# A change to a kernel

A Trainium2 kernel in Tile for eight cores. Each change is traced through the code before it is run; then its result is given, and at the end why.

## The inputs

From the reference program:

~~~python
D_MODEL = 1024
BATCH = 1
SEQ = 256
DEPTH = 2
HEAD_DIM = 64
FOX_HEADS = 8
SB_HEADS = 8
DIFF_HEADS = 4
DIFF_VDIM = 2 * HEAD_DIM
FOX_WIDTH = FOX_HEADS * HEAD_DIM
SB_WIDTH = SB_HEADS * HEAD_DIM
DIFF_QK_WIDTH = DIFF_HEADS * 2 * HEAD_DIM
DIFF_V_WIDTH = DIFF_HEADS * DIFF_VDIM
BRANCH_WIDTH = 512
N_BRANCHES = 3
Q_BLOCK = 128
FFN_DIM = 3584
N_EXPERTS = 8
TOP_K = 2
RMS_EPS = 1e-6
ALIBI_MAX_BIAS = 8.0
N_DENSE = (DEPTH + 1) // 2
N_MOE = DEPTH // 2
SPLIT_SIZES = (FOX_WIDTH, FOX_WIDTH, FOX_WIDTH, FOX_HEADS,
               SB_WIDTH, SB_WIDTH, SB_WIDTH,
               DIFF_QK_WIDTH, DIFF_QK_WIDTH, DIFF_V_WIDTH,
               N_BRANCHES * D_MODEL)
IN_DIM = sum(SPLIT_SIZES)
kernel_name = 'hybrid_fox_stickbreak_diffattn_moe_block'
_drawn_inputs = setup_float32
def setup_float32(seed: int = 0) -> dict:
    key = jax.random.key(0)
    ks = jax.random.split(key, 20)
    f32 = jnp.float32
    def nrm(k, shape, s):
        return jax.random.normal(k, shape, f32) * s
    return {
        'x': nrm(ks[0], (BATCH, SEQ, D_MODEL), 1.0),
        'c': nrm(ks[1], (BATCH, D_MODEL), 1.0),
        'w_ada': nrm(ks[2], (DEPTH, 2, D_MODEL, 3 * D_MODEL), D_MODEL ** -0.5),
        'b_ada': nrm(ks[3], (DEPTH, 2, 3 * D_MODEL), 0.01),
        'norm_g': 1.0 + nrm(ks[4], (DEPTH, 4, D_MODEL), 0.02),
        'w_in': nrm(ks[5], (DEPTH, D_MODEL, IN_DIM), D_MODEL ** -0.5),
        'fox_f_bias': 2.0 + nrm(ks[6], (DEPTH, FOX_HEADS), 0.5),
        'diff_lambda': nrm(ks[7], (DEPTH, 4, HEAD_DIM), 0.1),
        'diff_subln_g': 1.0 + nrm(ks[8], (DEPTH, DIFF_VDIM), 0.02),
        'w_branch': nrm(ks[9], (DEPTH, N_BRANCHES, BRANCH_WIDTH, D_MODEL), BRANCH_WIDTH ** -0.5),
        'w_out': nrm(ks[10], (DEPTH, D_MODEL, D_MODEL), D_MODEL ** -0.5),
        'ffn_w_gate': nrm(ks[11], (N_DENSE, D_MODEL, FFN_DIM), D_MODEL ** -0.5),
        'ffn_w_up': nrm(ks[12], (N_DENSE, D_MODEL, FFN_DIM), D_MODEL ** -0.5),
        'ffn_w_down': nrm(ks[13], (N_DENSE, FFN_DIM, D_MODEL), FFN_DIM ** -0.5),
        'moe_router': nrm(ks[14], (N_MOE, D_MODEL, N_EXPERTS), D_MODEL ** -0.5),
        'moe_w_gate': nrm(ks[15], (N_MOE, N_EXPERTS, D_MODEL, FFN_DIM), D_MODEL ** -0.5),
        'moe_w_up': nrm(ks[16], (N_MOE, N_EXPERTS, D_MODEL, FFN_DIM), D_MODEL ** -0.5),
        'moe_w_down': nrm(ks[17], (N_MOE, N_EXPERTS, FFN_DIM, D_MODEL), FFN_DIM ** -0.5),
    }
def setup_float32(seed=0):
    import zlib
    import numpy as np
    out = dict(_drawn_inputs(seed))
    spreads = {}
    factors = {}
    for name, (base, spread) in spreads.items():
        noise = np.random.default_rng([zlib.crc32(name.encode()), seed]).standard_normal(out[name].shape)
        drawn = base * np.exp(spread * noise) if base else spread * noise
        out[name] = __import__('jax').numpy.asarray(drawn.astype(out[name].dtype))
    for name, factor in factors.items():
        out[name] = (out[name] * factor).astype(out[name].dtype)
    return out
def setup_inputs():
    return {k: jnp.asarray(v).astype(jnp.bfloat16) for k, v in setup_float32(0).items()}
~~~

## The kernel

This version passes the check below. Parts that the changes do not touch are left out, as marked.

~~~python
import math
from concourse import mybir
import concourse.bass as bass
from concourse.masks import make_identity
from concourse.dve_ops import TENSOR_MUL_SAT
BF = mybir.dt.bfloat16
HF = mybir.dt.float16
F32 = mybir.dt.float32
AF = mybir.ActivationFunctionType
OP = mybir.AluOpType
AX = mybir.AxisListType
C8 = ("core_a", "core_b", "hbm")
G = [list(range(8))]
D = 1024
S = 256
NEG = -60000.0
FMAX = 3.4028234663852886e38
I32 = mybir.dt.int32
U32 = mybir.dt.uint32
ET = mybir.EngineType
def input_shard_spec():
    return {
# ... lines 23 to 33 left out
def kernel(tc, ins, outs):
# ... lines 35 to 39 left out
    LIMIT = 3.3
    def wload(o, i):
# ... lines 42 to 47 left out
        for q in range(len(last) - 1, -1, -1):
            if tot + last[q][1] > LIMIT:
                tc.add_manual_dep(ins_.ins, last[q][0].ins.name,
                                  mybir.DependencyInfo(mybir.DependencyClass.Sync, mybir.DependencyReason.DATA), reason="pace")
                break
            tot += last[q][1]
        last.append((ins_, cost))
        return ins_
    def after(a, b):
        tc.add_manual_dep(a.ins, b.ins.name,
                          mybir.DependencyInfo(mybir.DependencyClass.NoSync, mybir.DependencyReason.DATA), reason="order")
    PE, ACT, DVE = nc.tensor, nc.scalar, nc.vector
    WA, WB, WC = 8, 10, 4
    act = ACT.activation
    def table(f):
        ACT.preload_act_table(f)
    def exp_table():
        ACT.preload_act_table_set("natural_log_exp_and_others")
    with tc.sbuf_pool(name="const", bufs=1) as cp, tc.sbuf_pool(name="wgt", bufs=1) as wp, \
            tc.sbuf_pool(name="act", bufs=1) as ap, tc.sbuf_pool(name="sm", bufs=1) as sp, \
            tc.psum_pool(name="ps", bufs=1) as pp, \
            tc.manual_schedule(engines={ET.PE, ET.Activation, ET.DVE}):
        crow = cp.tile([8, 128], BF, name="crow")
        ACT.dma_start(out=crow[:], in_=ins["c"].rearrange("o (k p) -> (o k) p", p=128))
        prow = cp.tile([128, 128], BF, name="prow")
# ... lines 73 to 76 left out
        dlam = sp.tile([128, 2, 4, 64], BF, name="dlam", tag="spz")
        rout = cp.tile([128, 8, 8], BF, name="rout")
        exp_table()
        x_sb = ap.tile([128, 2, D], BF, name="x_sb", tag="yr")
        wload(x_sb[:, 0], ins["x"][0].rearrange("(t p) d -> p t d", p=128)[:, 0])
        def slot(nm):
            return wp.tile([128, 12032], BF, name=nm, tag="big", bufs=6)
        wada = {}
        slots = {n: slot(n) for n in ("adas", "mix0", "ffnf", "mix1", "ffnm0", "ffnm1")}
        adas = slots["adas"]
        wada00 = ap.tile([128, 3072], BF, name="wada00", tag="gm")
        def load_ada(l, h):
            i = 2 * l + h - 1
            t = (adas[:, 3072 * i:3072 * i + 3072] if i >= 0 else wada00[:]).rearrange("p (k f) -> p k f", k=8)
            src = ins["w_ada"][l, h].rearrange("(k p) f -> p k f", p=128)
            for q in range(4):
                wload(t[:, 2 * q:2 * q + 2], src[:, 2 * q:2 * q + 2])
            wada[l, h] = t
# ... lines 95 to 97 left out
        xo = ap.tile([32, D], BF, name="xo", tag="at")
        fb = cp.tile([128, 2], BF, name="fb")
        for l in range(2):
            nc.sync.dma_start(out=fb[:, l:l + 1], in_=ins["fox_f_bias"][l, bass.ds(pid_sp, 1)].unsqueeze(0).broadcast_to([128, 1]))
        identb = cp.tile([128, 128], BF, name="identb")
        make_identity(nc, identb[:])
        ident = cp.tile([128, 128], HF, name="ident")
        make_identity(nc, ident[:])
        def const(name, dt, v, n=128):
            t = cp.tile([128, n], dt, name=name)
            DVE.memset(t[:], v)
            return t
        def sel(t, step, op, fill, base, cm):
            nc.gpsimd.affine_select(out=t[:], in_=t[:], pattern=[[step, t.shape[-1]]], compare_op=op, fill=fill, base=base, channel_multiplier=cm)
# ... lines 112 to 121 left out
        big = ap.tile([128, 384], F32, name="big", tag="az")
        DVE.memset(big[:], 0.0)
        sgs = [ap.tile([128, 256], BF, name=f"sgs{i}") for i in range(2)]
        ats = [ap.tile([128, 256], BF, name=f"ats{i}") for i in range(4)]
# ... lines 126 to 129 left out
        sl = ap.tile([128, 4, 256], F32, name="sl", tag="oe")
        nc.gpsimd.iota(sl[:, 0, :], pattern=[[1, 256]], base=0, channel_multiplier=0, allow_small_or_imprecise_dtypes=True)
        sel(pctri, 1, OP.is_ge, 0.0, 0, -1)
        sel(cmask, -1, OP.is_ge, NEG, 0, 1)
# ... lines 134 to 136 left out
        iota = cp.tile([128, 512], HF, name="iota")
        nc.gpsimd.iota(iota[:], pattern=[[1, 512]], base=1, channel_multiplier=0, allow_small_or_imprecise_dtypes=True)
        iota8 = cp.tile([128, 8], F32, name="iota8")
        nc.gpsimd.iota(iota8[:], pattern=[[1, 8]], base=0, channel_multiplier=0, allow_small_or_imprecise_dtypes=True)
        def warm(n, w=512, bank=0):
            if n:
                t = pp.tile([128, 512], F32, name="warm", tag=f"bank{bank}")
                for _ in range(n):
                    PE.matmul(t[:, 0:w], ident[:], iotaz[:, 0:w], start=True, stop=True)
        W = {}
        def load_mixer(l):
            wi = ins["w_in"][l].rearrange("(k p) f -> p k f", p=128)
            hdp = pid_sp // 2
            sl_ = slots[f"mix{l}"]
            o = [0]
            def part(n, k):
                o[0] += n
                return sl_[:, o[0] - n:o[0]].rearrange("p (k f) -> p k f", k=k)
            t2 = part(3072, 8)
            t1 = part(3072, 8)
            t3 = part(3072, 8)
            tb = part(1024, 8)
            tb2 = part(512, 4)
            to = part(1024, 1)[:, 0, :]
            tf = part(8, 8)
            wload(tf, wi[:, :, bass.ds(pid_sp + 1536, 1)])
            def dpart(j, b):
                for q in range(2):
                    wload(t2[:, 4 * q:4 * q + 4, 128 * j:128 * j + 128], wi[:, 4 * q:4 * q + 4, bass.ds(hdp * 128 + b, 128)])
            def hpart(j, b):
                wload(t1[:, :, 64 * j:64 * j + 64], wi[:, :, bass.ds(pid_sp * 64 + b, 64)])
            dpart(0, 3080)
            dpart(1, 3592)
            for j, b in enumerate([0, 1544, 512, 2056]):
                hpart(j, b)
            dpart(2, 4104)
            hpart(4, 1024)
            hpart(5, 2568)
            for j in range(3):
                for q in range(2):
                    wload(t3[:, 4 * q:4 * q + 4, 128 * j:128 * j + 128], wi[:, 4 * q:4 * q + 4, bass.ds(pid_sp * 128 + 4616 + 1024 * j, 128)])
            wload(tb[0:64], ins["w_branch"][l, 0].rearrange("(r p) f -> p r f", p=64))
            wload(tb[64:128], ins["w_branch"][l, 1].rearrange("(r p) f -> p r f", p=64))
            wload(tb2, ins["w_branch"][l, 2].rearrange("(r p) f -> p r f", p=128))
            wload(to, ins["w_out"][l])
            W[l] = (t1, t2, tf, t3, tb, tb2, to)
        def gcol(j, f):
            return 128 * f + 512 * j
        def load_ffn(gsrc, usrc, dsrc, nm):
            sl_ = slots.pop(f"ffn{nm}", None) or slot(f"ffn{nm}")
            t = sl_[:, 0:7168].rearrange("p (k f) -> p k f", k=8)
            g = gsrc.rearrange("(k p) f -> p k f", p=128)
            u = usrc.rearrange("(k p) f -> p k f", p=128)
            for q in range(4):
                wload(t[:, 2 * q:2 * q + 2, 0:448], g[:, 2 * q:2 * q + 2, :])
                wload(t[:, 2 * q:2 * q + 2, 512:896], u[:, 2 * q:2 * q + 2, 0:384])
            wload(t[:, :, 448:512], u[:, :, 384:448])
            d = sl_[:, 7168:7168 + 4096].rearrange("p (k f) -> p k f", k=4)
            ds_ = dsrc[0:384].rearrange("(k p) f -> p k f", p=128)
            for q in range(3):
                wload(d[:, q:q + 1, :], ds_[:, q:q + 1, :])
            if nm == "f":
                wload(d[64:128, 3, :], dsrc[384:448, :])
            else:
                wload(d[:, 3, :], dsrc[320:448, :])
            return t, d
# ... lines 203 to 207 left out
        pc_ = pp.tile([128, 1024], BF, name="ppar", tag="bank5")
        PE.transpose(pc_[:, 0:8], crow[:], identb[0:8, 0:8])
        c_sb = cp.tile([128, 8], F32, name="c_sb")
        DVE.tensor_copy(c_sb[:], pc_[:, 0:8])
        cs = cp.tile([128, 8], F32, name="cs")
# ... lines 213 to 216 left out
        csil = cp.tile([128, 8, 2], BF, name="csil")
        DVE.tensor_copy(csil[:, :, 0], cs[:])
        DVE.tensor_tensor(csil[:, :, 1], cs[:], csil[:, :, 0], op=OP.subtract)
        ppar2 = pp.tile([128, 1024], BF, name="ppar2", tag="bank6")
        PE.transpose(ppar2[:, 0:128], prow[:], identb[:])
        par = cp.tile([128, 128], F32, name="par")
# ... lines 223 to 226 left out
        identf = cp.tile([8, 8], F32, name="identf")
        DVE.tensor_copy(identf[:], ident[0:8, 0:8])
        iotaz = cp.tile([128, 512], BF, name="iotaz")
        DVE.memset(iotaz[:], 0.0)
        def ada_mm(ps, i, l, h):
            w = wada[l, h]
            for t in range(3):
                for k in range(8):
                    PE.matmul(ps[:, 6 * i + 2 * t:6 * i + 2 * t + 2], w[:, k, 128 * t:128 * t + 128], csil[:, k, :], start=(k == 0), stop=(k == 7))
        def exchange(*parts):
            dsts = [p[0] for p in parts]
            with tc.collective(replica_groups=G, shared_outs=dsts, sems=len(parts)) as cc:
                sems = list(cc.sems)
                inc = [cc.remote_dma_broadcast_einops(d, s_, remote_sem=r, **{kind: pat}) for (d, s_, kind, pat), r in zip(parts, sems)]
                for d, r, n in zip(dsts, sems, inc):
                    cc.wait_inc(r, n, acquire=[d])
        def gather(dst, src, pattern):
            exchange((dst, src, "repeat", pattern))
        mods = {}
        ss = cp.tile([128, 2], F32, name="ss")
        rs0 = cp.tile([128, 2], F32, name="rs0")
        junk = ap.tile([128, D], F32, name="junk", tag="hev", bufs=2)
        xh = ap.tile([128, 2, D], HF, name="xh", tag="yb")
        def x_hat(t):
            act(junk[:], x_sb[:, t, :], AF.Square, accum_out=ss[:, t:t + 1])
            act(rs0[:, t:t + 1], ss[:, t:t + 1], AF.Ln, scale=1.0 / D, bias=eps[:])
            act(rs0[:, t:t + 1], rs0[:, t:t + 1], AF.Exp, scale=-0.5)
            DVE.tensor_scalar_mul(xh[:, t, :], x_sb[:, t, :], rs0[:, t:t + 1])
        x_hat(0)
        psa = pp.tile([128, 512], F32, name="ada00", tag="bank7")
        ada_mm(psa, 0, 0, 0)
        ar = cp.tile([128, 3], F32, name="adar00")
        DVE.tensor_reduce(ar[:], psa[:, 0:6].rearrange("p (t a) -> p t a", a=2), axis=AX.X, op=OP.add)
        m0 = cp.tile([128, 3], F32, name="m0")
        DVE.tensor_tensor(m0[:], ar[:], bada[:, 0, :], op=OP.add)
        M0 = cp.tile([128, 24], F32, name="M0")
# ... lines 263 to 265 left out
        XB = [0, 0, 0, 0, 1, 1, 1, 2]
        pxt = [pp.tile([128, 4, 256], HF, name=f"xt{b}", tag=f"bank{b}") for b in range(3)]
        for t in range(2):
            for k in range(8):
                PE.transpose(pxt[XB[k]][:, k % 4, 128 * t:128 * t + 128], xh[:, t, 128 * k:128 * k + 128], ident[:])
        half = DVE.snap(pid_dve % 2)
        hd = DVE.snap(pid_dve // 2)
        for h in (3, 2, 1, 0):
            DVE.tensor_scalar_mul(sl[:, h, :], sl[:, 0, :], float(2.0 ** (-8.0 * (h + 1) / 4)))
        def prep(l, h):
            m = mods[l, h]
            A = cp.tile([128, 8], F32, name=f"A{l}{h}")
            DVE.tensor_scalar_add(A[:], m[:, 8:16], 1.0)
            DVE.tensor_tensor(A[:], A[:], gall[:, l, 2 * h, :], op=OP.mult)
            GG = cp.tile([128, 8], F32, name=f"GG{l}{h}")
            DVE.tensor_tensor(GG[:], m[:, 16:24], gall[:, l, 2 * h + 1, :], op=OP.mult)
            return A, m[:, 0:8], GG
        mp = {(0, 0): prep(0, 0)}
        nlam = cp.tile([128, 2], F32, name="nlam")
        hT = ap.tile([128, 8, S], HF, name="hT0", tag="hev", bufs=2)
        A, B, _ = mp[0, 0]
        for k in range(8):
            src = pxt[XB[k]][:, k % 4, :]
            if XB[k] != 1:
                DVE.tensor_scalar(hT[:, k, :], src, A[:, k:k + 1], B[:, k:k + 1], op0=OP.mult, op1=OP.add)
            else:
                act(hT[:, k, :], src, AF.Identity, scale=A[:, k:k + 1], bias=B[:, k:k + 1])
        mb = cp.tile([128, 256], HF, name="mb")
        DVE.tensor_tensor(mb[:], big[:, bass.ds(128 - half * 128, 256)], sl[:].rearrange("p a b -> p (a b)")[:, bass.ds(hd * 256, 256)], op=OP.add)
        nfb = cp.tile([128, 2], F32, name="nfb")
        DVE.tensor_scalar_mul(nfb[:], fb[:], -1.0)
        xT = cp.tile([128, 8, 32], F32, name="xT")
        sxx = cp.tile([128, 32], F32, name="sxx")
        msm = cp.tile([128, 3, 3], F32, name="msm")
        M3 = cp.tile([128, 3, 24], F32, name="M3")
        rout32 = cp.tile([128, 8, 8], F32, name="rout32")
        rB = cp.tile([8, 1], F32, name="rB")
        def small_setup():
            pt = pp.tile([128, 1024], BF, name="xot", tag="bank6")
            for k in range(8):
                PE.transpose(pt[:, 32 * k:32 * k + 32], xo[:, 128 * k:128 * k + 128], identb[0:32, 0:32])
            DVE.tensor_copy(xT[:].rearrange("p k t -> p (k t)"), pt[:, 0:256])
            own_squares()
            DVE.tensor_copy(rout32[:], rout[:])
        def own_squares():
            sq = sp.tile([128, 8, 32], BF, name="sqx", tag="vd")
            act(sq[:], xT[:], AF.Square)
            st = pp.tile([128, 512], F32, name="stx", tag="bank7")
            for k in range(8):
                PE.matmul(st[:, 0:32], oneD[:], sq[:, k, :], start=(k == 0), stop=(k == 7))
            DVE.tensor_copy(sxx[:], st[:, 0:32])
        LM = [(0, 1), (1, 0), (1, 1)]
        def later_mods(*which):
            n = len(which)
            a = LM.index(which[0])
            ps = pp.tile([128, 512], F32, name="adas", tag=f"bank{5 if n == 1 else 7}")
            for i, (l, h) in enumerate(which):
                ada_mm(ps, i, l, h)
            r = cp.tile([128, 3 * n], F32, name=f"adarr{n}")
            DVE.tensor_reduce(r[:], ps[:, 0:6 * n].rearrange("p (t a) -> p t a", a=2), axis=AX.X, op=OP.add)
            DVE.tensor_tensor(msm[:, a:a + n, :].rearrange("p a t -> p (a t)"), r[:], bada[:, 1 + a:1 + a + n, :].rearrange("p a t -> p (a t)"), op=OP.add)
            MM = cp.tile([128, 8, 3 * n], F32, name=f"MM{n}")
            def prepare():
                DVE.tensor_copy(M3[:, a:a + n, :].rearrange("p a (r t) -> p a r t", t=3), MM[:].rearrange("p r (a t) -> p a r t", t=3))
                for i, w in enumerate(which):
                    mods[w] = M3[:, a + i, :]
                    mp[w] = prep(*w)
            return prepare, (MM[:], msm[:, a:a + n, :].rearrange("p a t -> p (a t)"), "repeat", "R p t -> S p R t")
        def bk(v):
            return v.unsqueeze(2).broadcast_to([128, 8, 32])
        def bt(v):
            return v.unsqueeze(1).broadcast_to([128, 8, 32])
        def rsqrt_ms(o, i):
            act(o, i, AF.Ln, bias=eps[:])
            act(o, o, AF.Exp, scale=-0.5)
        def chain(yps, l, h, nxt, MM=None, warms=(0, 0)):
            y3 = yps.rearrange("p (k t) -> p k t", t=32)
            sqy = sp.tile([128, 8, 32], BF, name="sqy", tag="kT")
            act(sqy[:], y3, AF.Square)
            yg = sp.tile([128, 8, 32], F32, name="yg")
            DVE.tensor_tensor(yg[:], y3, bk(mp[l, h][2][:]), op=OP.mult)
            st = pp.tile([128, 512], F32, name="st", tag="bank7")
            for k in range(8):
                PE.matmul(st[:, 0:32], oneD[:], sqy[:, k, :], start=(k == 0), stop=(k == 7))
            r = sp.tile([128, 32], F32, name="rstd")
            if nxt is not None:
                xy = sp.tile([128, 8, 32], BF, name="xy", tag="dk")
                DVE.tensor_tensor(xy[:], xT[:], yg[:], op=OP.mult)
                sgg = sp.tile([128, 8, 32], BF, name="sgg", tag="qT")
                act(sgg[:], yg[:], AF.Square)
                st2 = pp.tile([128, 512], F32, name="st2", tag="bank1")
# ... lines 357 to 360 left out
            if nxt is None:
                rsqrt_ms(r[:], st[:, 0:32])
                DVE.tensor_tensor(yg[:], yg[:], bt(r[:]), op=OP.mult)
                xb = sp.tile([128, 8, 32], BF, name="xb", tag="dk")
# ... lines 365 to 367 left out
            xa = sp.tile([128, 8, 32], F32, name="xa")
            ya_ = sp.tile([128, 8, 32], F32, name="yga")
            A, B, _ = mp[nxt]
            DVE.tensor_tensor(xa[:], xT[:], bk(A[:]), op=OP.mult)
            DVE.tensor_tensor(ya_[:], yg[:], bk(A[:]), op=OP.mult)
            q = sp.tile([128, 32], F32, name="qs")
# ... lines 374 to 377 left out
            r2 = sp.tile([128, 32], F32, name="rstd2")
# ... lines 379 to 382 left out
            if nxt == (1, 1):
                pl = pp.tile([128, 512], F32, name="pl", tag="bank6")
                for k in range(8):
                    PE.matmul(pl[0:8, 0:32], rout32[:, k, :], xa[:, k, :], start=(k == 0), stop=(k == 7))
            hx = sp.tile([128, 8, 32], F32, name="hx", tag="yga")
            hm = sp.tile([128, 8, 32], HF, name="hm", tag="vs")
# ... lines 389 to 392 left out
            if nxt == (1, 1):
                lgo = sp.tile([8, 32], F32, name="lgo")
                DVE.tensor_tensor(lgo[:], pl[0:8, 0:32], r2[0:8, :], op=OP.mult)
                DVE.tensor_scalar_add(lgo[:], lgo[:], rB[:])
            ev = ap.tile([128, 8, S], HF, name="hev", tag="hev", bufs=2)
            parts = [(ev[:, c].rearrange("p k (r t) -> p k r t", t=32), hm[:, c], "repeat", "R p k t -> S p k R t") for c in H2]
            if nxt == (1, 1):
                lga = sp.tile([8, 8, 32], F32, name="lga")
                parts.insert(0, (lga[:], lgo[:], "repeat", "R p t -> S p R t"))
            exchange(*parts)
            DVE.tensor_tensor(yg[:], yg[:], bt(r[:]), op=OP.mult)
            DVE.tensor_tensor(xT[:], xT[:], yg[:], op=OP.add)
            if MM is not None:
                MM()
                prb = pp.tile([128, 512], F32, name="prb", tag="bank6")
                for k in range(8):
                    PE.matmul(prb[0:8, 0:1], rout32[:, k, :], M3[:, 2, k:k + 1], start=(k == 0), stop=(k == 7))
                DVE.tensor_copy(rB[:], prb[0:8, 0:1])
            if nxt == (1, 1):
                return ev, lga
            warm(warms[1])
            own_squares()
            warm(warms[0])
            return ev, lga
        def reduce_y(yacc, between=None, warms=0, wbank=0):
            yb = ap.tile([128, 8, 8, 32], HF, name="yb")
            for i in range(4):
                eng = DVE.tensor_copy if i % 2 == 0 else ACT.copy
                eng(yb[:].rearrange("p s k t -> p k s t")[:, 2 * i:2 * i + 2], yacc[i][:].rearrange("p (k s t) -> p k s t", k=2, t=32))
            yr = ap.tile([128, 8, 256], HF, name="yr")
            parts = [(yr[:], yb[:].rearrange("p s k t -> p s (k t)"), "rearrange", "R p S f -> S p R f")]
            res = None
            if between is not None:
                res, part = between()
                parts.append(part)
            exchange(*parts)
            if between is not None:
                small_setup()
            warm(warms, bank=wbank)
            py = pp.tile([128, 512], F32, name="pyr", tag="bank6")
            for r in range(8):
                PE.matmul(py[:, 0:256], ident[:], yr[:, r, :], start=(r == 0), stop=(r == 7))
            return py[:, 0:256], res
        def accs():
            return [pp.tile([128, 512], F32, name=f"yacc{i}", tag=f"bank{2 + i}") for i in range(4)]
        def lambdas():
            for l in range(2):
                lam_init = 0.8 - 0.6 * math.exp(-0.3 * l)
                pr = sp.tile([128, 2, 64], F32, name="pr")
                dv = dlam[:, l].rearrange("p (a b) f -> p a b f", b=2)
                DVE.tensor_tensor(pr[:], dv[:, :, 0, :], dv[:, :, 1, :], op=OP.mult)
                s2 = sp.tile([128, 2], F32, name="s2")
                DVE.tensor_reduce(s2[:], pr[:], axis=AX.X, op=OP.add)
                act(s2[:], s2[:], AF.Exp)
                DVE.tensor_tensor(nlam[:, l:l + 1], s2[:, 1:2], s2[:, 0:1], op=OP.subtract)
                DVE.tensor_scalar_add(nlam[:, l:l + 1], nlam[:, l:l + 1], -lam_init)
        def mixer(l, hT):
            t1, t2, tf, t3, tb, tb2, to = W[l]
            lam_init = 0.8 - 0.6 * math.exp(-0.3 * l)
            def bank(b, name, dt=F32):
                return pp.tile([128, 512 if dt == F32 else 1024], dt, name=name, tag=f"bank{b}")
            def acc(o, lhs, rhs):
                for k in range(8):
                    PE.matmul(o, lhs(k), rhs(k), start=(k == 0), stop=(k == 7))
            def mm(o, a, b, start=False, stop=False):
                PE.matmul(o, a, b, start=start, stop=stop, skip_group_check=True)
            def hk(k):
                return hT[:, k, :]
            def acc2(*groups):
                for h4 in range(2):
                    for gi, (o, lhs, rhs) in enumerate(groups):
                        for k in range(4 * h4, 4 * h4 + 4):
                            PE.matmul(o, lhs(k), rhs(k), start=(gi == 0 and k == 0), stop=(k == 7), skip_group_check=True)
            pf = bank(7, "pf")
            pd = bank(2, "pd")
            acc2((pd[:, 0:256], lambda k: t2[:, k, 0:128], hk), (pd[:, 256:512], lambda k: t2[:, k, 128:256], hk))
            acc2((pf[:, 0:1], lambda k: hT[:, k, 0:128], lambda k: tf[:, k, :]), (pf[:, 1:2], lambda k: hT[:, k, 128:256], lambda k: tf[:, k, :]))
            f1 = sp.tile([128, 2], F32, name="f1")
            DVE.tensor_scalar(f1[:], pf[:, 0:2], -1.0, nfb[:, l:l + 1], op0=OP.mult, op1=OP.add)
            f2 = sp.tile([128, 2], F32, name="f2")
            act(f2[:], f1[:], AF.Abs)
            act(f2[:], f2[:], AF.Exp, scale=-1.0)
            act(f2[:], f2[:], AF.Ln, bias=1.0)
            if l == 0:
                lambdas()
            sf = sp.tile([128, 2], F32, name="sf")
            DVE.scalar_tensor_tensor(sf[:], f1[:], 0.0, f2[:], op0=OP.max, op1=OP.add)
            sfh = sp.tile([128, 2, 2], HF, name="sfh")
            DVE.tensor_copy(sfh[:, 0, :], sf[:])
            DVE.tensor_tensor(sfh[:, 1, :], sf[:], sfh[:, 0, :], op=OP.subtract)
            dq = sp.tile([128, 128], HF, name="dq")
            DVE.tensor_scalar_mul(dq[:], pd[:, bass.ds(half * 128, 128)], 0.125)
            nsf = sp.tile([128, 4, 128], HF, name="nsf")
            DVE.tensor_copy(nsf[:], sfh[:].rearrange("p a t -> p (a t)").unsqueeze(2).broadcast_to([128, 4, 128]))
            dk = sp.tile([128, 256], HF, name="dk")
            ACT.copy(dk[:], pd[:, 256:512])
            pq = bank(0, "pq")
            acc(pq[:, 0:256], lambda k: t1[:, k, 0:128], hk)
            qT = sp.tile([128, 256], HF, name="qT")
            DVE.tensor_scalar_mul(qT[:], pq[:, 0:256], 0.125)
            pD = [bank(5 + j, f"pD{j}") for j in range(2)]
            for j in range(2):
                mm(pD[j][:, 0:256], dq[64 * j:64 * j + 64, :], dk[64 * j:64 * j + 64, :], start=True)
            for j in range(2):
                mm(pD[j][:, 0:256], ident[:], mb[:], stop=True)
            mx = sp.tile([128, 4], F32, name="mx")
            sm = sp.tile([128, 4], F32, name="sm")
            rc = sp.tile([128, 4], F32, name="rc")
            pde = sp.tile([128, 2, 256], HF, name="pde")
            for j in range(2):
                DVE.tensor_reduce(mx[:, 2 + j:3 + j], pD[j][:, 0:256], axis=AX.X, op=OP.max, negate=True)
            acc(pq[:, 256:512], lambda k: t1[:, k, 128:256], hk)
            kT = sp.tile([128, 256], HF, name="kT")
# ... lines 506 to 512 left out
            dgd = sp.tile([128, 2, 128], HF, name="dgd")
# ... lines 514 to 530 left out
            az = sp.tile([128, 384], F32, name="az")
# ... lines 532 to 543 left out
            vd = sp.tile([128, 2, 128], HF, name="vd")
            DVE.tensor_copy(vd[:].rearrange("p a b -> p (a b)"), pv[:, 0:256])
            eTd = sp.tile([128, 256], HF, name="eTd")
            DVE.tensor_copy(eTd[:], pTd[:, 0:256])
            acc(pvs[:, 128:256], lambda k: hT[:, k, 128:256], lambda k: t1[:, k, 256:384])
            spz = sp.tile([128, 384], F32, name="spz")
            DVE.scalar_tensor_tensor(spz[:], pz[:, 0:384], 0.0, az[:], op0=OP.max, op1=OP.add)
            pe = sp.tile([128, 384], HF, name="pe")
# ... lines 552 to 559 left out
            vs = sp.tile([128, 2, 128], HF, name="vs")
            ACT.copy(vs[:].rearrange("p a b -> p (a b)"), pvs[:, 0:256])
            DVE.reciprocal(rc[:, 0:2], sm[:, 0:2])
            dgf = sp.tile([128, 2, 128], HF, name="dgf")
            for j in range(2):
                DVE.tensor_scalar_mul(dgf[:, j, :], ident[:], rc[:, j:j + 1])
            dsq = sp.tile([128, 128], F32, name="dsq")
            dss = sp.tile([128, 1], F32, name="dss")
# ... lines 568 to 574 left out
            ae = sp.tile([128, 384], HF, name="ae")
            act(ae[:], pz[:, 0:384], AF.Exp)
            table(AF.Sigmoid)
            eT = sp.tile([128, 384], HF, name="eT")
            DVE.tensor_copy(eT[:], pTf[:, 0:384])
            odn = sp.tile([128, 128], HF, name="odn")
# ... lines 581 to 584 left out
            pot = bank(1, "pot", HF)
            PE.transpose(pot[:, 0:128], odn[:], ident[:])
            mm(po[64:128, 0:256], vs[:, 0, 64:128], ae[:, 0:256], start=True)
            mm(po[64:128, 128:256], vs[:, 1, 64:128], ae[:, 256:384], stop=True)
            od = sp.tile([128, 128], HF, name="od")
            DVE.tensor_scalar(od[:], pot[:, 0:128], subgf[:, l:l + 1], 1.0 - lam_init, op0=OP.mult, op1=OP.mult)
            oex = ap.tile([128, 3072], HF, name="oex", tag="oe")
            oed = oex[:, 0:1024].rearrange("p (r f) -> p r f", r=8)
            oe = oex[:, 1024:3072].rearrange("p (r f) -> p r f", r=8)
            osl = sp.tile([128, 256], HF, name="osl")
            DVE.tensor_copy(osl[:], po[:, 0:256])
            parts = [(oed, od[:], "repeat", "R p f -> S p R f"), (oe, osl[:], "repeat", "R p f -> S p R f")]
            ready = None
            if l == 0:
                ready, part = later_mods((0, 1))
                parts.append(part)
            exchange(*parts)
            pgA = bank(0, "pgA")
            pgB = bank(7, "pgB")
            gm = ap.tile([128, 1536], F32, name="gm", tag="gm")
# ... lines 605 to 623 left out
            mb_ = sp.tile([128, 256], HF, name="mgb", tag="eTd")
            DVE.tensor_tensor(mb_[:], mg[:, 0, :], mg[:, 1, :], op=OP.add)
            if ready is not None:
                ready()
            ya = accs()
            for j in range(8):
                PE.matmul(ya[j // 2][:, 256 * (j % 2):256 * (j % 2) + 256], to[:, 128 * j:128 * j + 128], mb_[:], start=True, stop=True)
            return ya
        ffnw = load_ffn(ins["ffn_w_gate"][0], ins["ffn_w_up"][0], ins["ffn_w_down"][0], "f")
        ya = mixer(0, hT)
        load_mixer(1)
        moew = [load_ffn(ins["moe_w_gate"][0, e], ins["moe_w_up"][0, e], ins["moe_w_down"][0, e], f"m{e}") for e in range(8)]
        py, MM = reduce_y(ya, lambda: later_mods((1, 0), (1, 1)), warms=5)
        hh, _ = chain(py, 0, 0, (0, 1), MM, warms=(3, WB))
        table(AF.Silu)
        ya = accs()
        at = ap.tile([128, 4, S], HF, name="at", tag="at")
        wt, wd = ffnw
        def fdown(f):
            p0 = 64 if f == 3 else 0
            for j in range(8):
                PE.matmul(ya[j // 2][:, 256 * (j % 2):256 * (j % 2) + 256], wd[p0:128, f, 128 * j:128 * j + 128], at[p0:128, f, :],
                          start=(f == 0 and j % 2 == 0), stop=(f == 3), skip_group_check=True)
        for f in range(4):
            pg = pp.tile([128, 512], F32, name="pgu", tag=f"bank{f % 2}")
# ... lines 649 to 653 left out
            if f == 0:
                for q in range(4):
                    j = q % 2
                    for k in range(4 * (q // 2), 4 * (q // 2) + 4):
                        PE.matmul(pg[:, 256 * j:256 * j + 256], wt[:, k, 512 * j:512 * j + 128], hh[:, k, :], start=(q == 0 and k == 0), stop=(k == 7), skip_group_check=True)
            up = pg[64:128, 0:256] if f == 3 else pg[:, 256:512]
            sg = sp.tile([128, 256], F32, name="sg", tag=["az", "spz"][f % 2])
            act(sg[p0:128, :], pg[0:128 - p0, 0:256], AF.Silu)
            DVE.tensor_tensor(at[p0:128, f, :], sg[p0:128, :], up, op=OP.mult)
            if f > 0:
                fdown(f - 1)
        fdown(3)
        exp_table()
        py, _ = reduce_y(ya, warms=WA)
        hT, _ = chain(py, 0, 1, (1, 0), warms=(3, WB))
        ya = mixer(1, hT)
        py, _ = reduce_y(ya, warms=WA)
        hh, lga = chain(py, 1, 0, (1, 1), warms=(3, WB))
        gu = [pp.tile([128, 512], F32, name=f"gu{i}", tag=f"bank{i}") for i in range(2)]
        ya = accs()
        for i in range(2):
            DVE.memset(gu[i][:], 0.0)
        table(AF.Silu)
        for q in range(3):
            ACT.copy(ya[q][:], iotaz[:])
        warm(4, bank=6)
        prt = pp.tile([128, 512], F32, name="prt", tag="bank7")
        lgf = lga[:].rearrange("p r t -> p (r t)")
        for t in range(2):
            PE.transpose(prt[:, 8 * t:8 * t + 8], lgf[:, 128 * t:128 * t + 128], identf[:])
        hTok = ap.tile([128, 2, D], HF, name="hTok", tag="yr")
        warm(2, bank=6)
        ptk = [pp.tile([128, 1024], HF, name="ptk", tag=f"bank{6 + t}") for t in range(2)]
# ... lines 687 to 692 left out
        lg = sp.tile([128, 2, 8], F32, name="lg")
        DVE.tensor_copy(lg[:].rearrange("p a b -> p (a b)"), prt[:, 0:16])
        m8 = sp.tile([128, 2, 8], F32, name="m8")
        mi = sp.tile([128, 2, 8], U32, name="mi")
# ... lines 697 to 699 left out
        z2 = sp.tile([128, 2], F32, name="z2")
        DVE.tensor_tensor(z2[:], m8[:, :, 1], m8[:, :, 0], op=OP.subtract)
        mf = sp.tile([128, 2, 2], F32, name="mf")
        DVE.tensor_copy(mf[:], mi[:, :, 0:2])
        iob = iota8[:].unsqueeze(1).broadcast_to([128, 2, 8])
        isk = [sp.tile([128, 2, 8], HF, name=f"is{a}") for a in range(2)]
        for a in range(2):
            DVE.tensor_tensor(isk[a][:], iob, mf[:, :, a:a + 1].broadcast_to([128, 2, 8]), op=OP.is_equal)
        mk = sp.tile([128, 2, 8], HF, name="mk")
        DVE.tensor_tensor(mk[:], isk[0][:], isk[1][:], op=OP.add)
        lt = [sp.tile([128, 2, 8], HF, name=f"lt{a}") for a in range(2)]
# ... lines 711 to 719 left out
        ci = sp.tile([1, 8], I32, name="ci")
        DVE.tensor_scalar_max(ci[:], pos[0:1, 16:24], 1.0)
        slot1 = sp.tile([128, 2, 8], F32, name="slot1")
        poss = sp.tile([128, 32], F32, name="poss")
# ... lines 724 to 730 left out
        P = {}
        def onehot(e):
            P[e] = ap.tile([128, 2, 256], BF, name="P", tag="P", bufs=2)
            for t in range(2):
                DVE.tensor_scalar(P[e][:, t, :], iota[:, 0:256], slot1[:, t, e:e + 1], None, op0=OP.is_equal)
# ... lines 736 to 738 left out
        _, cnt[ET.DVE] = nc.values_load_multi_w_load_instructions(ci[0:1, :], engines=[ET.DVE], min_val=1, max_val=256, skip_runtime_bounds_check_because=why)
        def shapes(e):
            c = cnt[ET.PE][e]
            PE.move_shape([PE.shape_register(e)], [[(1, c)]])
            c = cnt[ET.Activation][e]
            ACT.move_shape([ACT.shape_register(e), ACT.shape_register(8 + e)], [[(1, c)], [(1, c), (256, 2)]])
            c = cnt[ET.DVE][e]
            DVE.move_shape([DVE.shape_register(e), DVE.shape_register(8 + e)], [[(1, c), (256, 2)], [(1, c)]])
        def dmm(e, o, w, r, **k):
            g = PE.shape_register(e)
            PE.matmul(o.shape_from_register(g), w, r.shape_from_register(g), skip_group_check=True, **k)
        hTg = {}
        def gather_e(e, h_):
            if h_ == 0:
                shapes(e)
                hTg[e] = ap.tile([128, 8, 256], BF, name="hTg", tag="hev", bufs=2)
            for q in range(2):
                gp = pp.tile([128, 512], F32, name="gp", tag=f"bank{6 + q}")
# ... lines 757 to 775 left out
        oi = sp.tile([1, 8], I32, name="oi")
        DVE.tensor_copy(poss[:], pos[:, 0:32])
        DVE.tensor_scalar_min(oi[:], poss[0:1, 24:32], 512.0)
        def offsets():
            _, o_ = nc.values_load_multi_w_load_instructions(oi[0:1, :], engines=[ET.Activation, ET.DVE], min_val=0, max_val=512, skip_runtime_bounds_check_because="clamped to 512 above")
            off.extend(o_)
        def packing():
            w12 = sp.tile([128, 2, 2], F32, name="w12")
            DVE.tensor_scalar(w12[:, 0, :], z2[:], -0.5, 0.5, op0=OP.mult, op1=OP.add)
            DVE.tensor_scalar(w12[:, 1, :], z2[:], 0.5, 0.5, op0=OP.mult, op1=OP.add)
            pse = sp.tile([128, 2, 8], F32, name="pse")
            DVE.scalar_tensor_tensor(pse[:], poss[:, 0:16].rearrange("p (a b) -> p a b", a=2), 1.0, poss[:, 24:32].unsqueeze(1).broadcast_to([128, 2, 8]), op0=OP.add, op1=OP.add)
            ps12 = sp.tile([128, 2, 2], F32, name="ps12")
            for a in range(2):
                pm = sp.tile([128, 2, 8], F32, name="pm", bufs=2)
                DVE.tensor_tensor(pm[:], pse[:], isk[a][:], op=OP.mult)
                DVE.tensor_reduce(ps12[:, a, :], pm[:], axis=AX.X, op=OP.add)
            ps.extend([ps12, w12])
        Cmb = ap.tile([128, 4, 256], HF, name="Cmb", tag="at")
        pcx = []
        def combine_cols(t):
            if t == 0:
                pcx.append(ap.tile([128, 2, 2, 512], HF, name="pc", tag="yb"))
            pc = pcx[0][:, t]
            for a in range(2):
                DVE.tensor_scalar(pc[:, a, :], iota[:], ps[0][:, a, t:t + 1], ps[1][:, a, t:t + 1], op0=OP.is_equal, op1=OP.mult)
            DVE.tensor_tensor(pc[:, 0, :], pc[:, 0, :], pc[:, 1, :], op=OP.add)
        def combine_rows():
            pcs = pp.tile([128, 1024], HF, name="pcs", tag="bank6")
            for t in range(2):
                for s_ in range(4):
                    PE.transpose(pcs[:, 256 * s_ + 128 * t:256 * s_ + 128 * t + 128], pcx[0][:, t, 0, 128 * s_:128 * s_ + 128], ident[:])
            ACT.copy(Cmb[:].rearrange("p a b -> p (a b)"), pcs[:])
        yT = [ap.tile([128, 4, 768], HF, name=f"yT{i}", tag=["oe", "gm"][i]) for i in range(2)]
# ... lines 810 to 822 left out
        def down(e, f):
            for j in (0, 1, 4, 5, 6, 7, 2, 3):
                dmm(e, ya[j // 2][:, 256 * (j % 2):256 * (j % 2) + 256], moew[e][1][:, f, 128 * j:128 * j + 128], ats[f][:],
                    start=(f == 0 and j % 2 == 0), stop=(f == 3))
        def evac(e, half_):
            for q in (half_, 2 + half_):
                o = yT[q // 2][:, 2 * (q % 2):2 * (q % 2) + 2, bass.ds(off[e], 256)]
                (DVE.tensor_copy if q < 2 else ACT.copy)(o, ya[q][:].rearrange("p (a b) -> p a b", a=2))
        def slots_to_rows(s_):
            pt = pp.tile([128, 1024], HF, name="yst", tag=f"bank{[6, 7, 2, 3][s_]}")
            for j in range(8):
                PE.transpose(pt[:, 128 * j:128 * j + 128], yT[j // 4][:, j % 4, 128 * s_:128 * s_ + 128], ident[:])
            for q in range(2):
                (DVE.tensor_copy if q == 0 else ACT.copy)(yS[s_ // 2][:, s_ % 2, 512 * q:512 * q + 512], pt[:, 512 * q:512 * q + 512])
        def to_tokens(s_):
            for j in range(8):
                PE.matmul(yt[j // 2][:, 256 * (j % 2):256 * (j % 2) + 256], yS[s_ // 2][:, s_ % 2, 128 * j:128 * j + 128], Cmb[:, s_, :],
                          start=(s_ == 0 and j % 2 == 0), stop=(s_ == 3), skip_group_check=True)
# ... lines 841 to 867 left out
        yS.append(ap.tile([128, 2, D], HF, name="yS0", tag="yb"))
# ... lines 869 to 874 left out
        yt = [pp.tile([128, 512], F32, name=f"ytok{i}", tag=f"bank{b}") for i, b in enumerate([0, 1, 6, 7])]
        to_tokens(0)
        to_tokens(1)
        yS.append(ap.tile([128, 2, D], HF, name="yS1", tag="hev", bufs=2))
# ... lines 879 to 883 left out
        py, _ = reduce_y(yt, warms=12, wbank=4)
        xb = chain(py, 1, 1, None)
        po = pp.tile([128, 1024], BF, name="pout", tag="bank0")
# ... lines 887 to 889 left out
        ob = sp.tile([128, 256], BF, name="ob", tag="vd")
        DVE.tensor_copy(ob[:], po[:, 0:256])
        oall = ap.tile([128, 8, 256], BF, name="oall", tag="hev", bufs=2)
# ... lines 893 to 897 left out
~~~

## The check

Each version is built for the chip and then run in the instruction-level simulator with its race detector on. The run must end, and the outputs must be finite and agree with the reference within bounds. A version can fail by a data race, a semaphore race, a deadlock, NaN or inf, wrong values, a read of memory that it has not written, or a refusal by the build. The simulator fills memory that was never written with NaN and refuses most reads of bytes that still belong to an earlier tile. Tile gives a tile its slot at its first write; tiles of one tag take their slots in the order in which the code first writes them, while other ready work may be reordered; a deadlock over slots is found when the kernel is built.

## Change 1, to the kernel above

~~~diff
--- before.py
+++ after.py
@@ -57,7 +57,7 @@
         tc.add_manual_dep(a.ins, b.ins.name,
                           mybir.DependencyInfo(mybir.DependencyClass.NoSync, mybir.DependencyReason.DATA), reason="order")
     PE, ACT, DVE = nc.tensor, nc.scalar, nc.vector
-    WA, WB, WC = 8, 10, 4
+    WA = 12
     act = ACT.activation
     def table(f):
         ACT.preload_act_table(f)
@@ -74,7 +74,7 @@
         ACT.dma_start(out=prow[8:72, :], in_=ins["norm_g"].rearrange("l n (k p) -> (l n k) p", p=128))
         ACT.dma_start(out=prow[72:84, :], in_=ins["b_ada"].rearrange("l h (t p) -> (l h t) p", p=128))
         ACT.dma_start(out=prow[84:86, :], in_=ins["diff_subln_g"][:, :])
-        dlam = sp.tile([128, 2, 4, 64], BF, name="dlam", tag="spz")
+        dlam = ap.tile([128, 2, 4, 64], BF, name="dlam", tag="P", bufs=2)
         rout = cp.tile([128, 8, 8], BF, name="rout")
         exp_table()
         x_sb = ap.tile([128, 2, D], BF, name="x_sb", tag="yr")
@@ -138,11 +138,14 @@
         nc.gpsimd.iota(iota[:], pattern=[[1, 512]], base=1, channel_multiplier=0, allow_small_or_imprecise_dtypes=True)
         iota8 = cp.tile([128, 8], F32, name="iota8")
         nc.gpsimd.iota(iota8[:], pattern=[[1, 8]], base=0, channel_multiplier=0, allow_small_or_imprecise_dtypes=True)
-        def warm(n, w=512, bank=0):
-            if n:
-                t = pp.tile([128, 512], F32, name="warm", tag=f"bank{bank}")
-                for _ in range(n):
-                    PE.matmul(t[:, 0:w], ident[:], iotaz[:, 0:w], start=True, stop=True)
+        def warm(n, bank=0, on=None):
+            on = iotaz[:] if on is None else on
+            w = 1
+            for d in on.shape[1:]:
+                w *= d
+            t = pp.tile([128, 512], F32, name="warm", tag=f"bank{bank}")
+            for _ in range(n):
+                PE.matmul(t[:, 0:w], ident[:], on, start=True, stop=True)
         W = {}
         def load_mixer(l):
             wi = ins["w_in"][l].rearrange("(k p) f -> p k f", p=128)
@@ -270,8 +273,6 @@
                 PE.transpose(pxt[XB[k]][:, k % 4, 128 * t:128 * t + 128], xh[:, t, 128 * k:128 * k + 128], ident[:])
         half = DVE.snap(pid_dve % 2)
         hd = DVE.snap(pid_dve // 2)
-        for h in (3, 2, 1, 0):
-            DVE.tensor_scalar_mul(sl[:, h, :], sl[:, 0, :], float(2.0 ** (-8.0 * (h + 1) / 4)))
         def prep(l, h):
             m = mods[l, h]
             A = cp.tile([128, 8], F32, name=f"A{l}{h}")
@@ -280,8 +281,20 @@
             GG = cp.tile([128, 8], F32, name=f"GG{l}{h}")
             DVE.tensor_tensor(GG[:], m[:, 16:24], gall[:, l, 2 * h + 1, :], op=OP.mult)
             return A, m[:, 0:8], GG
-        mp = {(0, 0): prep(0, 0)}
+        mp = {}
         nlam = cp.tile([128, 2], F32, name="nlam")
+        def lambdas(l):
+            lam_init = 0.8 - 0.6 * math.exp(-0.3 * l)
+            pr = sp.tile([128, 2, 64], F32, name="pr")
+            dv = dlam[:, l].rearrange("p (a b) f -> p a b f", b=2)
+            DVE.tensor_tensor(pr[:], dv[:, :, 0, :], dv[:, :, 1, :], op=OP.mult)
+            s2 = sp.tile([128, 2], F32, name="s2")
+            DVE.tensor_reduce(s2[:], pr[:], axis=AX.X, op=OP.add)
+            act(s2[:], s2[:], AF.Exp)
+            DVE.tensor_tensor(nlam[:, l:l + 1], s2[:, 1:2], s2[:, 0:1], op=OP.subtract)
+            DVE.tensor_scalar_add(nlam[:, l:l + 1], nlam[:, l:l + 1], -lam_init)
+        lambdas(0)
+        mp[0, 0] = prep(0, 0)
         hT = ap.tile([128, 8, S], HF, name="hT0", tag="hev", bufs=2)
         A, B, _ = mp[0, 0]
         for k in range(8):
@@ -290,6 +303,8 @@
                 DVE.tensor_scalar(hT[:, k, :], src, A[:, k:k + 1], B[:, k:k + 1], op0=OP.mult, op1=OP.add)
             else:
                 act(hT[:, k, :], src, AF.Identity, scale=A[:, k:k + 1], bias=B[:, k:k + 1])
+        for h in (3, 2, 1, 0):
+            DVE.tensor_scalar_mul(sl[:, h, :], sl[:, 0, :], float(2.0 ** (-8.0 * (h + 1) / 4)))
         mb = cp.tile([128, 256], HF, name="mb")
         DVE.tensor_tensor(mb[:], big[:, bass.ds(128 - half * 128, 256)], sl[:].rearrange("p a b -> p (a b)")[:, bass.ds(hd * 256, 256)], op=OP.add)
         nfb = cp.tile([128, 2], F32, name="nfb")
@@ -307,8 +322,10 @@
             DVE.tensor_copy(xT[:].rearrange("p k t -> p (k t)"), pt[:, 0:256])
             own_squares()
             DVE.tensor_copy(rout32[:], rout[:])
+        sqx = []
         def own_squares():
             sq = sp.tile([128, 8, 32], BF, name="sqx", tag="vd")
+            sqx.append(sq[:])
             act(sq[:], xT[:], AF.Square)
             st = pp.tile([128, 512], F32, name="stx", tag="bank7")
             for k in range(8):
@@ -402,17 +419,17 @@
             exchange(*parts)
             DVE.tensor_tensor(yg[:], yg[:], bt(r[:]), op=OP.mult)
             DVE.tensor_tensor(xT[:], xT[:], yg[:], op=OP.add)
+            if nxt == (1, 1):
+                return ev, lga
+            warm(warms[1], on=hm[:])
+            own_squares()
             if MM is not None:
                 MM()
                 prb = pp.tile([128, 512], F32, name="prb", tag="bank6")
                 for k in range(8):
                     PE.matmul(prb[0:8, 0:1], rout32[:, k, :], M3[:, 2, k:k + 1], start=(k == 0), stop=(k == 7))
                 DVE.tensor_copy(rB[:], prb[0:8, 0:1])
-            if nxt == (1, 1):
-                return ev, lga
-            warm(warms[1])
-            own_squares()
-            warm(warms[0])
+            warm(warms[0], on=sqx[-1])
             return ev, lga
         def reduce_y(yacc, between=None, warms=0, wbank=0):
             yb = ap.tile([128, 8, 8, 32], HF, name="yb")
@@ -421,6 +438,7 @@
                 eng(yb[:].rearrange("p s k t -> p k s t")[:, 2 * i:2 * i + 2], yacc[i][:].rearrange("p (k s t) -> p k s t", k=2, t=32))
             yr = ap.tile([128, 8, 256], HF, name="yr")
             parts = [(yr[:], yb[:].rearrange("p s k t -> p s (k t)"), "rearrange", "R p S f -> S p R f")]
+            warm(warms, bank=wbank, on=yb[:, 7].rearrange("p k t -> p (k t)"))
             res = None
             if between is not None:
                 res, part = between()
@@ -428,24 +446,12 @@
             exchange(*parts)
             if between is not None:
                 small_setup()
-            warm(warms, bank=wbank)
             py = pp.tile([128, 512], F32, name="pyr", tag="bank6")
             for r in range(8):
                 PE.matmul(py[:, 0:256], ident[:], yr[:, r, :], start=(r == 0), stop=(r == 7))
             return py[:, 0:256], res
         def accs():
             return [pp.tile([128, 512], F32, name=f"yacc{i}", tag=f"bank{2 + i}") for i in range(4)]
-        def lambdas():
-            for l in range(2):
-                lam_init = 0.8 - 0.6 * math.exp(-0.3 * l)
-                pr = sp.tile([128, 2, 64], F32, name="pr")
-                dv = dlam[:, l].rearrange("p (a b) f -> p a b f", b=2)
-                DVE.tensor_tensor(pr[:], dv[:, :, 0, :], dv[:, :, 1, :], op=OP.mult)
-                s2 = sp.tile([128, 2], F32, name="s2")
-                DVE.tensor_reduce(s2[:], pr[:], axis=AX.X, op=OP.add)
-                act(s2[:], s2[:], AF.Exp)
-                DVE.tensor_tensor(nlam[:, l:l + 1], s2[:, 1:2], s2[:, 0:1], op=OP.subtract)
-                DVE.tensor_scalar_add(nlam[:, l:l + 1], nlam[:, l:l + 1], -lam_init)
         def mixer(l, hT):
             t1, t2, tf, t3, tb, tb2, to = W[l]
             lam_init = 0.8 - 0.6 * math.exp(-0.3 * l)
@@ -466,6 +472,10 @@
             pf = bank(7, "pf")
             pd = bank(2, "pd")
             acc2((pd[:, 0:256], lambda k: t2[:, k, 0:128], hk), (pd[:, 256:512], lambda k: t2[:, k, 128:256], hk))
+            dq = sp.tile([128, 128], HF, name="dq")
+            DVE.tensor_scalar_mul(dq[:], pd[:, bass.ds(half * 128, 128)], 0.125)
+            dk = sp.tile([128, 256], HF, name="dk")
+            ACT.copy(dk[:], pd[:, 256:512])
             acc2((pf[:, 0:1], lambda k: hT[:, k, 0:128], lambda k: tf[:, k, :]), (pf[:, 1:2], lambda k: hT[:, k, 128:256], lambda k: tf[:, k, :]))
             f1 = sp.tile([128, 2], F32, name="f1")
             DVE.tensor_scalar(f1[:], pf[:, 0:2], -1.0, nfb[:, l:l + 1], op0=OP.mult, op1=OP.add)
@@ -473,23 +483,17 @@
             act(f2[:], f1[:], AF.Abs)
             act(f2[:], f2[:], AF.Exp, scale=-1.0)
             act(f2[:], f2[:], AF.Ln, bias=1.0)
-            if l == 0:
-                lambdas()
+            pq = bank(0, "pq")
+            acc(pq[:, 0:256], lambda k: t1[:, k, 0:128], hk)
+            qT = sp.tile([128, 256], HF, name="qT")
+            DVE.tensor_scalar_mul(qT[:], pq[:, 0:256], 0.125)
             sf = sp.tile([128, 2], F32, name="sf")
             DVE.scalar_tensor_tensor(sf[:], f1[:], 0.0, f2[:], op0=OP.max, op1=OP.add)
             sfh = sp.tile([128, 2, 2], HF, name="sfh")
             DVE.tensor_copy(sfh[:, 0, :], sf[:])
             DVE.tensor_tensor(sfh[:, 1, :], sf[:], sfh[:, 0, :], op=OP.subtract)
-            dq = sp.tile([128, 128], HF, name="dq")
-            DVE.tensor_scalar_mul(dq[:], pd[:, bass.ds(half * 128, 128)], 0.125)
             nsf = sp.tile([128, 4, 128], HF, name="nsf")
             DVE.tensor_copy(nsf[:], sfh[:].rearrange("p a t -> p (a t)").unsqueeze(2).broadcast_to([128, 4, 128]))
-            dk = sp.tile([128, 256], HF, name="dk")
-            ACT.copy(dk[:], pd[:, 256:512])
-            pq = bank(0, "pq")
-            acc(pq[:, 0:256], lambda k: t1[:, k, 0:128], hk)
-            qT = sp.tile([128, 256], HF, name="qT")
-            DVE.tensor_scalar_mul(qT[:], pq[:, 0:256], 0.125)
             pD = [bank(5 + j, f"pD{j}") for j in range(2)]
             for j in range(2):
                 mm(pD[j][:, 0:256], dq[64 * j:64 * j + 64, :], dk[64 * j:64 * j + 64, :], start=True)
@@ -593,6 +597,8 @@
             oe = oex[:, 1024:3072].rearrange("p (r f) -> p r f", r=8)
             osl = sp.tile([128, 256], HF, name="osl")
             DVE.tensor_copy(osl[:], po[:, 0:256])
+            if l == 0:
+                lambdas(1)
             parts = [(oed, od[:], "repeat", "R p f -> S p R f"), (oe, osl[:], "repeat", "R p f -> S p R f")]
             ready = None
             if l == 0:
@@ -633,8 +639,8 @@
         ya = mixer(0, hT)
         load_mixer(1)
         moew = [load_ffn(ins["moe_w_gate"][0, e], ins["moe_w_up"][0, e], ins["moe_w_down"][0, e], f"m{e}") for e in range(8)]
-        py, MM = reduce_y(ya, lambda: later_mods((1, 0), (1, 1)), warms=5)
-        hh, _ = chain(py, 0, 0, (0, 1), MM, warms=(3, WB))
+        py, MM = reduce_y(ya, lambda: later_mods((1, 0), (1, 1)), warms=7)
+        hh, _ = chain(py, 0, 0, (0, 1), MM, warms=(5, 6))
         table(AF.Silu)
         ya = accs()
         at = ap.tile([128, 4, S], HF, name="at", tag="at")
@@ -665,10 +671,10 @@
         fdown(3)
         exp_table()
         py, _ = reduce_y(ya, warms=WA)
-        hT, _ = chain(py, 0, 1, (1, 0), warms=(3, WB))
+        hT, _ = chain(py, 0, 1, (1, 0), warms=(5, 6))
         ya = mixer(1, hT)
         py, _ = reduce_y(ya, warms=WA)
-        hh, lga = chain(py, 1, 0, (1, 1), warms=(3, WB))
+        hh, lga = chain(py, 1, 0, (1, 1), warms=(5, 6))
         gu = [pp.tile([128, 512], F32, name=f"gu{i}", tag=f"bank{i}") for i in range(2)]
         ya = accs()
         for i in range(2):
~~~

### Trace

1. The hunks in order.
   - Constants: `WA = 12` replaces `WA, WB, WC`.
   - `dlam` moves from `sp` tag "spz" to `ap` tag "P", bufs=2.
   - `warm` loses `w` and gains `on`, the moving operand; it writes its own "warm" tile.
   - The `sl` scaling moves from before `prep` to after the `hT` loop.
   - `lambdas` takes `l` and moves up. `lambdas(0)` runs before `prep(0, 0)`; `lambdas(1)` runs in mixer 0 after `osl`.
   - `own_squares` records `sq[:]` in `sqx`.
   - In `chain`, the `(1, 1)` return, `warm(hm)` and `own_squares` now precede `MM()`, and the last warm reads `sqx[-1]`.
   - In `reduce_y`, `warm` moves ahead of `between()` and the exchange and reads `yb[:, 7]`.
   - In `mixer`, `dq` and `dk` move ahead of the `pf` products, and `pq`/`qT` ahead of `sf`.
   - The warm counts change.

2. Constants. Printed uses of `WB` are the three `warms=(3, WB)`, all replaced by `(5, 6)`. `WC` has no printed use. Callers left as they were are `warm(4, bank=6)` and `warm(2, bank=6)`, which pass `bank` by name. A use of `WC` or `w` in a left-out line cannot be excluded, but no printed line shows one.

3. `dlam` slot. Its size is 2·4·64·2 = 1024 bytes. `P` is `[128, 2, 256]` BF, also 1024 bytes, with the same bufs=2, so "P" does not grow. "spz" keeps its largest tile, 384·4 = 1536 bytes.
   First writes in tag "P" go `dlam`, first `P`, second `P`. The second `P` takes the slot that `dlam` leaves, and the last reader of `dlam` is `lambdas(1)` in mixer 0, long before any `onehot`. No slot wait points backwards.

4. Who fills `dlam` before `lambdas(0)`? The load itself is on a left-out line. The old reader sat early in `mixer(0)`. Could the load be written between the new reader and the old one? The code from `mp = {}` to the old `lambdas()` call is printed in order, apart from left-out lines inside functions not yet called there. It has no `dlam` write, so the load precedes both places. Pacing in `wload` ties loads to earlier loads, as far as printed, so DVE waiting here does not hold the load back.

5. `lambdas(0)` across engines. DVE writes `pr` and `s2`, ACT runs `act(s2[:], s2[:], AF.Exp)`, DVE writes `nlam[:, 0:1]`. In ACT order this Exp comes after `x_hat` and before the Identity copies of `hT`. It needs only the DVE reduce, which needs only `dlam`, so no cycle arises. `mp = {}` is filled by `mp[0, 0] = prep(0, 0)` before `A, B, _ = mp[0, 0]`.

6. `lambdas(1)`. It reuses `pr` and `s2`, whose last readers were in `lambdas(0)`. It writes `nlam[:, 1:2]`, which mixer 1 is the first to need; mixer 0 needs column 0.
   Its Exp follows `table(AF.Sigmoid)`. Would Exp then run with the wrong set? The Trainium skill's ScalarE page warns that a missing function gives a wrong result without a fault, and says that a back-end pass puts a load before every activation that needs one. So the cost is a table load rather than a wrong value.

7. `sl`. The loop still runs h = 3, 2, 1, 0, so `sl[:, 0, :]` is overwritten last. `mb` still reads after it. Between the old and new positions nothing printed reads `sl`, and `oex`, next in tag "oe", comes much later.

8. `warm` in `reduce_y`. `yb[:, 7]` is `[128, 8, 32]`, contiguous, flattened to 256. The copies i = 0, 1, 2, 3 write k = 0..1, 2..3, 4..5, 6..7 for all eight s, so every byte of s = 7 is written before the read.
   Banks: the first three calls use bank 0. Its earlier tile is `pgA` after a mixer, or `pgu` with f = 2 after the FFN. PE waits for the bank, and the readers of those tiles are upstream of `yb`. The last call uses bank 4 while `yt` holds 0, 1, 6, 7; bank 4 was `ya[2]`, read by `evac` before `to_tokens`.
   PE now waits for all four copies before `later_mods`. Those copies wait for `yacc`, whose matmuls are earlier on PE. The exchange does not feed the warm, so no loop appears. PE and the remote DMA only both read `yb`.

9. `warm(warms[1], on=hm[:])`. `hm` is `[128, 8, 32]` HF, so w = 8·32 = 256 and the output is `t[:, 0:256]` F32, 1024 bytes within one bank. The stationary `ident` is HF. The lines writing `hm` are left out; the exchange sends `hm[:, c]` for c in `H2` into all of `ev`, which the next stage reads at k = 0..7, so `hm` is filled. Its tag "vs" is next written in a mixer, after this read.
   Is a three-dimensional moving operand against a two-dimensional output legal? Both cover 256 elements per partition. SBUF operands carry later dims as element steps along the partition, and these dims are contiguous. The loop computing w by multiplication handles exactly this form. A builder check for equal shapes is not shown, so a small doubt stays.

10. `warm(warms[0], on=sqx[-1])`. The last appended entry is the `sq` from the `own_squares` just run. It is BF against HF `ident`; the old warm paired `iotaz`, BF, with the same `ident`. The tile holds tag "vd", next written by a later mixer's `vd` or a later `sqx`, both after this read in program order. The values are finite squares and the "warm" tile is never read, so nothing reaches an output.

11. `MM()` after `own_squares`. `prepare` fills `M3` and `mp[(1, 0)]`, `mp[(1, 1)]`; these are needed at the next two chains. PE order is warm (bank 0), `stx` (bank 7), `prb` (bank 6), warm (bank 0). Bank 7's `st` is read before, and bank 6's `pyr` is read by `sqy` and `yg`. `sxx` is rewritten after `xT` is updated, as the next chain needs. `MM` is not passed at `(1, 1)`, so the earlier return skips nothing.

12. Mixer order. `dq` reads 128 columns of `pd[:, 0:256]` by DVE and `dk` reads `pd[:, 256:512]` by ACT, both bank 2. Reads by two engines on one bank collide on the chip. Tile orders any same-bank pair of two engines within a tensor, so the pair is serialised. PE meanwhile writes `pf` in bank 7 and `pq` in bank 0.
   `dk` shares its tag with `xy`, and `qT` with `sgg`; both were made in the previous chain, with the printed uses ahead of this mixer.
   `qT` needs `pq[:, 0:256]`, and PE reaches that group without waiting on `sf`. The later group in `pq[:, 256:512]` clears bits, not data, and still comes after the `qT` read in program order. `nsf` is still written from `sfh` after its two halves.

13. Weighing. No write, wait or slot comes out backwards. The riskiest new access is the warm reading `yb[:, 7]` ahead of the exchange, closed by the four copies that together cover k = 0..7. Remaining doubts are the three-dimensional moving operand and unseen uses of `WC`. The forecast is that the version passes.

Verdict before the run: it passes the check (chance of passing: 83 in 100).

### Result

The version passed the check.

## Why change 1 passed

A near version deadlocked:

~~~text
concourse.bass_interp.DeadlockException: Deadlock detected!
Tile spz_533 (needed by I-534, InstTensorScalarPtr from kernel.py::554) is waiting for a slot of tag 'spz' (without tag= or offset=, a tile's tag is its name) of pool 'sm' (bufs=1); all of that tag's slots are held by dlam_122.
Tile ffnm2_749 (needed by I-750, InstDMACopy from kernel.py::46) is waiting for a slot of tag 'big' of pool 'wgt' (bufs=6); all of that tag's slots are held by adas_127, ffnf_129, ffnm0_131, ffnm1_132, mix0_128, mix1_130.
If the tiles on a line above must be live at the same time, raise bufs= for their tag or give some of them another tag.
[cut]
~~~

From that version to this one:

~~~diff
--- before.py
+++ after.py
@@ -75,5 +75,5 @@
         ACT.dma_start(out=prow[72:84, :], in_=ins["b_ada"].rearrange("l h (t p) -> (l h t) p", p=128))
         ACT.dma_start(out=prow[84:86, :], in_=ins["diff_subln_g"][:, :])
-        dlam = sp.tile([128, 2, 4, 64], BF, name="dlam", tag="spz")
+        dlam = ap.tile([128, 2, 4, 64], BF, name="dlam", tag="P", bufs=2)
         rout = cp.tile([128, 8, 8], BF, name="rout")
         exp_table()
@@ -422,5 +422,5 @@
             if nxt == (1, 1):
                 return ev, lga
-            warm(warms[1], on=hm[:, 4:8])
+            warm(warms[1], on=hm[:])
             own_squares()
             if MM is not None:
~~~

The place most likely to break was the late reader of `dlam`. The change splits the lambda work: `lambdas(1)` now runs after `osl`, near the end of mixer 0, and its `dv` still reads `dlam`.

In the near version `dlam` carried `tag="spz"` in a pool with bufs=1. Mixer 0 writes `spz[:]` with `DVE.scalar_tensor_tensor` before it reaches `lambdas(1)`. That write needs the slot, the slot is freed only after the last reader of `dlam`, and that reader is a DVE instruction that the code places behind the write. DVE is among the engines of `tc.manual_schedule`, and the deadlock shows that the reader was not moved ahead of the write. The message names the pair: spz_533 waits and dlam_122 holds the slot. Its ffnm2_749 line is likely a consequence, since the "big" slots are released by work behind the stuck DVE.

The rule, from the message and the stated slot behaviour, is that a tile takes its slot at its first write and, if no slot of its tag is spare, waits until a holder is released. Here `tag="P", bufs=2` keeps `dlam` out of that queue. The other line that differs, the operand of `warm` in `chain`, uses no slot of "spz" and comes after mixer 0. The first tiles to need that tag again are the expert `P` tiles of `onehot`, well after mixer 0, and the size stays 1024 bytes. In the kernel before the change `dlam` could share "spz" because both lambdas were computed early in mixer 0, ahead of the `spz` write.

The trace in hindsight. Step 3 decided it: `lambdas(1)` as last reader, long before any `onehot`. Which `P` takes the slot that `dlam` leaves is not shown, since both slots are free by then. It did not say that the old "spz" tag would have deadlocked.

Step 9 is false where it says of "vs" that it "is next written in a mixer": after the first chain, the `hm` of `chain(py, 0, 1, ...)` writes it before mixer 1. That is still after the warm read.

Step 12 is false for mixer 0 in "both were made in the previous chain": no chain precedes mixer 0; for mixer 1 it holds.

Step 4 is false in "functions not yet called there": `wload`, whose lines 42 to 47 are left out, is called there through `load_ffn`. The printed calls give it other tiles to fill, so the conclusion stands.

Steps 4, 9 and part of 11 rested on left-out lines (the `dlam` load, the writes of `hm`, the reads of `st`). The pass settles the three-dimensional moving operand and the doubt over `WC` for the build and simulator; on a chip, not run.

To carry over. When a reader of a tile is moved later on a manually scheduled engine, find the next tile of its tag: if that tile's first write comes earlier on the same engine than the moved reader and no slot is spare, the build deadlocks.
